# A change to a kernel

A Trainium2 kernel in raw Bass. Each change is traced through the code before it is run; then its result is given, and at the end why.

## The inputs

From the reference program:

~~~python
D_MODEL = 1024
BATCH = 1
SEQ = 256
DEPTH = 2
N_MIXERS = 2
N_META = 16
N_HEADS = 16
QK_NOPE_DIM = 64
QK_ROPE_DIM = 32
QK_HEAD_DIM = QK_NOPE_DIM + QK_ROPE_DIM
V_HEAD_DIM = 64
Q_LORA_RANK = 384
KV_LORA_RANK = 256
ROPE_THETA = 10000.0
Q_BLOCK = 128
POOL_WINDOWS = (2, 4, 8, 16)
N_POOL_GROUPS = len(POOL_WINDOWS)
POOL_GROUP_DIM = D_MODEL // N_POOL_GROUPS
D_FF = 2816
CONV_WIDTH = 3
NORM_EPS = 1e-6
N_MLA_LAYERS = len(range(0, DEPTH, N_MIXERS))
N_POOL_LAYERS = DEPTH - N_MLA_LAYERS
DEPTH_2 = 1
GLA_HEADS = 4
GLA_DK = 64
GLA_DV = 128
GLA_QK_DIM = GLA_HEADS * GLA_DK
GLA_V_DIM = GLA_HEADS * GLA_DV
GATE_RANK = 16
GATE_NORMALIZER = 16.0
CHUNK = 64
CONV_DIM = 512
IN_SPLITS = (GLA_QK_DIM, GLA_QK_DIM, GLA_V_DIM, GLA_V_DIM, GATE_RANK, CONV_DIM, CONV_DIM, CONV_DIM)
IN_DIM = sum(IN_SPLITS)
MIX_DIM = GLA_V_DIM + CONV_DIM
FFN_HIDDEN = int(math.ceil(8 * D_MODEL / 3 / 256) * 256)
PLE_DIM = 256
_drawn_inputs = setup_inputs
def setup_inputs(seed=0):
    out = dict(first_inputs(seed))
    for name, value in second_inputs(seed + 1).items():
        if name != "x":
            out[name + "_2"] = value
    return out
def setup_inputs(seed=0):
    import zlib
    import numpy as np
    out = dict(_drawn_inputs(seed))
    spreads = {}
    factors = {'ffn_conv_b': 4.541, 'b_gate_2': 7.221, 'gn_g_2': 7.096, 'ln2_g_2': 3.187, 'ln3_g_2': 8.0}
    for name, (base, spread) in spreads.items():
        noise = np.random.default_rng([zlib.crc32(name.encode()), seed]).standard_normal(out[name].shape)
        drawn = base * np.exp(spread * noise) if base else spread * noise
        out[name] = __import__('jax').numpy.asarray(drawn.astype(out[name].dtype))
    for name, factor in factors.items():
        out[name] = (out[name] * factor).astype(out[name].dtype)
    return out
~~~

## The kernel

This version passes the check below. Parts that the changes do not touch are left out, as marked.

~~~python
from contextlib import ExitStack
import numpy as np
import concourse.bass as bass
from concourse import mybir
F32 = mybir.dt.float32
F32R = mybir.dt.float32r
BF16 = mybir.dt.bfloat16
I32 = mybir.dt.int32
ALU = mybir.AluOpType
ACT = mybir.ActivationFunctionType
AX = mybir.AxisListType.X
BY_SQRT = ("a0", "cq", "ck", "a1", "post0", "f0", "fpost0", "post1", "fpost1", "out")
LOOPED = ("e", "fpost0", "fpost1")
P = 128
D = 1024
DC = D // P
META, SEQ = 16, 256
T1 = META + SEQ
HISTORY = 2
FF = 2816
FC = FF // P
NH, NOPE, ROPE, VD = 16, 64, 32, 64
# ... lines 23 to 32 left out
SCALE = float(NOPE + ROPE) ** -0.5
# ... lines 34 to 41 left out
SLOT = 24 * P
# ... lines 43 to 48 left out
NORM_BANK, R_BANK = 6, 7
# ... lines 50 to 52 left out
PIECES = DC // 2
# ... lines 54 to 61 left out
OVER_D, OVER_Q, OVER_KV, OVER_HEAD = range(4)
# ... lines 63 to 89 left out
FIRST_UNIT, FIRST_BLOCK, UNITS, BLOCKS = {}, {}, [], []
for _name, _units, _tiles, _blocks, _eng in STREAM:
    FIRST_UNIT[_name], FIRST_BLOCK[_name] = len(UNITS), len(BLOCKS)
    for _u in range(_units):
        _n, _engs = len(UNITS), _eng
        for _b in range(_blocks):
            _eng = _engs[_b % len(_engs)]
            _bank = BANKS[_name][_b] if _name in BANKS else WO_BANKS[_u][_b] if _name == "wo" else (3 * (_n % 2) + _b) % 6
            BLOCKS.append(dict(unit=_n, eng=_eng, bank=_bank,
                               freed=1 + sum(1 for x in BLOCKS if x["eng"] == _eng)))
        UNITS.append(dict(name=_name, u=_u, tiles=_tiles, first=len(BLOCKS) - _blocks, blocks=_blocks))
        _eng = _engs
BY_NAME = {s[0]: s for s in STREAM}
for _i, _x in enumerate(BLOCKS):
# ... lines 104 to 110 stand in the diff
def pool_counts(n):
    first = n
    while first > 0 and not pool_share(first - 1):
        first -= 1
    return n - first + 1
def vector_cols(n):
    if not pool_share(n):
        return UNITS[n]["tiles"] * P
    return UNITS[n]["tiles"] * P // 3 if UNITS[n]["name"] == "uqn" else (3 * UNITS[n]["tiles"] // 4) * P
class Steps:
    def __init__(self, engine, sem, marks):
        self.engine, self.sem, self.marks = engine, sem, marks
# ... lines 123 to 130 left out
    def step(self, name=None):
        self.n += 1
        if name is not None:
            self.marks[name] = (self.engine, self.n, self.label if self.i is not None else None)
        return self.sem, 1
    def now(self):
        return self.sem, self.n if self.i is None else self.i * self.stride + self.n
def program(nc, dram, marks, final):
    ctx = ExitStack()
    with ctx:
# ... lines 141 to 145 left out
        def done(name, i=None):
            engine, n, loop = marks.get(name, ("scalar", 1, None))
            stride = marks.get(("stride", engine, loop), 1)
            if final and name not in marks:
                raise KeyError(name)
            if isinstance(i, tuple):
                i, n = i[0], n - i[1] * stride
            return step_sems[engine], n if i is None else i * stride + n
        products = sem("products")
        high_parts, low_parts_v, low_parts_g = sem("high_parts"), sem("low_parts_v"), sem("low_parts_g")
        freed = {"v": sem("freed_v"), "a": sem("freed_a")}
        loaded = [sem("weights_loaded_0"), sem("weights_loaded_1")]
# ... lines 158 to 166 left out
        raw = [sb(f"raw{s}", [P, SLOT]) for s in range(2)]
        wh = [sb(f"w_high{s}", [P, SLOT], F32R) for s in range(2)]
        wl = [sb(f"w_low{s}", [P, SLOT], F32R) for s in range(2)]
# ... lines 170 to 174 left out
        uh = sb("u_high", [P, DC, T1], F32R)
        ul = sb("u_low", [P, DC, T1], F32R)
        acc = sb("acc", [P, 1, 3 * P])
# ... lines 178 to 192 left out
        Q = sb("q_heads", [P, NH, T1], stack=mla)
        K = sb("k_heads", [P, NH, T1], stack=mla)
# ... lines 195 to 234 left out
        bank = [ctx.enter_context(nc.psum_tensor(f"bank{b}", [P, 512], F32)) for b in range(8)]
# ... lines 236 to 242 left out
        def pcol(name, j=0, n=1):
            return par[:, bass.ds(PCOLS[name] + j, n)]
        flat = lambda t: t.rearrange("p a t -> p (a t)")
        first_weights, first_u = flat(K[:, :, :]), Q[:, 0:DC, :]
# ... lines 247 to 250 left out
        def first_pieces():
            w = UNITS[0]["tiles"] * P // PIECES
            return [slice(p * w, (p + 1) * w) for p in range(PIECES)]
        @block.sync
        def _(sp):
            sp.dma_start(par[:, 0:DC], dram["par"][:, 0:DC]).then_inc(gains_in, 16)
            for p, cols in enumerate(first_pieces()):
                sp.dma_start(h[:, 2 * p:2 * p + 2, :], dram["h0"][:, 2 * p:2 * p + 2, :]).then_inc(h_in[p], 16)
                sp.dma_start(first_weights[:, cols], dram["w_dq"][0, :, cols])\
                    .then_inc(loaded[0] if p == PIECES - 1 else pieces_in[p], 16)
            sp.dma_start(ident[:, :], dram["ident"]).then_inc(ident_in, 16)
            def slot_free(n, shared=True):
                sp.wait_ge(high_parts, n - 1)
                sp.wait_ge(low_parts_v, n - 1)
                if shared:
                    sp.wait_ge(low_parts_g, n - 1)
            def q_rope_out(q4):
                sp.wait_ge(*done(f"q rope {q4}"))
                sp.wait_ge(freed["v"], BLOCKS[FIRST_BLOCK["uqr"] + q4]["freed"])
# ... lines 270 to 273 left out
            for name, units, tiles, _, _ in STREAM:
                n0, cols, src = FIRST_UNIT[name], tiles * P, dram["w_" + name]
                if units < 8:
                    for u in range(units):
# ... lines 278 to 282 left out
                        if n == 2:
                            sp.wait_ge(loaded[0], 16)
# ... lines 285 to 291 left out
                        sp.dma_start(dst, from_).then_inc(loaded[n % 2], 16)
                        if name == "uv":
                            sp.wait_ge(*done("k rope full"))
                            sp.dma_start(K[64:P, :, :], kr[64:P, :].unsqueeze(1).to_broadcast([64, NH, T1]))\
                                .then_inc(k_rope_in, 16)
                        if name == "uv":
                            q_rope_out(0)
                        if name == "wo" and u == 0:
                            for q4 in range(1, 4):
                                q_rope_out(q4)
                        if n == 1:
                            for dst, src_ in ((par[:, DC:NPAR], dram["par"][:, DC:NPAR]),
# ... lines 304 to 310 stand in the diff
                    with sp.Fori(0, (units - apart) // 2) as i:
                        for k in range(apart, apart + 2):
                            n = 2 * i + (n0 + k)
                            slot_free(n, pool_share(n0 + k - 2))
                            sp.dma_start(raw[(n0 + k) % 2][:, 0:cols], src[2 * i + k, :, :])\
                                .then_inc(loaded[(n0 + k) % 2], 16)
                if name == "down0":
# ... lines 318 to 320 left out
                    sp.wait_ge(*done(f"x full 0 {FC}"))
# ... lines 322 to 332 left out
        def first_half(n):
            return vector_cols(n) // P // 2 * P
# ... lines 335 to 347 left out
        def _(pe):
            S = Steps("tensor", step_sems["tensor"], marks)
            def parts_ready(n, i=None):
                at = n + 1 if i is None else 2 * i + (n + 1)
                pe.wait_ge(high_parts, at)
                pe.wait_ge(low_parts_v, at)
# ... lines 354 to 360 left out
            def three(out, hi, lo, rhi, rlo, start, stop):
                nc.tensor.matmul(out, hi, rhi, start=start, stop=False)
                nc.tensor.matmul(out, hi, rlo, start=False, stop=False)
                return nc.tensor.matmul(out, lo, rhi, start=False, stop=stop)
            def weights(n, j):
                return wh[n % 2][:, j * P:(j + 1) * P], wl[n % 2][:, j * P:(j + 1) * P]
            def unit(n, T, xs, chunk_ready=None, middle=None, i=None, order=None, first_low=None, between={}):
                U = UNITS[n]
                nb, kc = U["blocks"], U["tiles"] // U["blocks"]
                if first_low is not None:
                    pe.wait_ge(*done(first_low))
                elif n > 0:
                    parts_ready(n, i)
                for b in range(nb):
                    bank_free(U["first"] + b, i, 2 * nb)
                for at, k in enumerate(order or range(kc)):
                    high_ready, low_ready = chunk_ready if isinstance(chunk_ready, tuple) else (chunk_ready, None)
                    if high_ready is not None:
                        high_ready(k)
                    if middle is not None and at == kc // 2:
                        middle()
                    if first_low is not None and k * nb * P == first_half(n):
                        parts_ready(n)
                    if at in between:
                        between[at]()
                    out = [bank[BLOCKS[U["first"] + b]["bank"]][:, 0:T] for b in range(nb)]
                    if low_ready is not None:
                        for b in range(nb):
                            hi, lo = weights(n, k * nb + b)
                            nc.tensor.matmul(out[b], hi, xs[0][:, k, 0:T], start=at == 0, stop=False)
                            nc.tensor.matmul(out[b], lo, xs[0][:, k, 0:T], start=False, stop=False)
                        low_ready(k)
                    for b in range(nb):
                        hi, lo = weights(n, k * nb + b)
                        if low_ready is not None:
                            last = nc.tensor.matmul(out[b], hi, xs[1][:, k, 0:T], start=False, stop=at == kc - 1)
                        else:
                            last = three(out[b], hi, lo, xs[0][:, k, 0:T], xs[1][:, k, 0:T], at == 0, at == kc - 1)
                        if at == kc - 1:
                            last.then_inc(products, 1)
            def whole_unit(n, T, h_ready):
                U = UNITS[n]
# ... lines 403 to 410 left out
                        last = nc.tensor.matmul(bank[BLOCKS[U["first"] + b]["bank"]][:, 0:T], whole(n)[:, tile], h[:, k, 0:T],
                                                start=k == 0, stop=k == kc - 1)
# ... lines 413 to 419 left out
                    nc.tensor.matmul(bank[BLOCKS[b]["bank"]][:, 0:T1], whole(n)[:, 0:P], whole(n)[:, 0:T1], start=True, stop=True)
            def blocks_in_turn(n, T, operands, kc, first_low=None, first=0, middle=None, between={}):
                U = UNITS[n]
# ... lines 423 to 438 left out
            def norm_sums(name, after, squares, last_chunk=False, over_what=None, late=(DC - 1,)):
                n, sums = len(squares), bank[NORM_BANK]
                what = over_what or [OVER_D] * n
                pe.wait_ge(*done(*after) if isinstance(after, tuple) else done(after))
                if over_what is not None:
                    nc.tensor.matmul(sums[:, 0:n], eps_w[:, :], ones[:, 0:n], start=True, stop=False,
                                     skip_group_check=True)
                for c, x in enumerate(squares):
                    last = nc.tensor.matmul(sums[0:x.shape[1], c:c + 1], x, over[:, what[c]:what[c] + 1],
                                            start=over_what is None and c == 0,
                                            stop=not last_chunk and c == n - 1, skip_group_check=True)
                for k in late if last_chunk else ():
                    if k == DC - 1:
                        last_sums(name, n)
                    else:
                        chunk_sums(name, n, k)
                if not last_chunk:
                    last.then_inc(*S.step(f"{name} sums"))
# ... lines 457 to 467 left out
            def norm_rows(name, outs, first=0, signal=None):
                pe.wait_ge(*done(f"{name} inverse"))
                w = norm_height(name)
                for c, out in enumerate(outs):
                    unit_rows = ident if name in BY_SQRT else row_ident
                    last = nc.tensor.matmul(out, ny[0:w, first + c:first + c + 1].to_broadcast([w, P]),
                                            unit_rows[0:w, 0:out.shape[1]], start=True, stop=True)
                last.then_inc(*S.step(signal or f"{name} rows"))
# ... lines 476 to 480 left out
                    nc.tensor.matmul(bank[BLOCKS[b]["bank"]][:, 0:T1], wh[n % 2][:, 0:P], wh[n % 2][:, 0:T1],
                                     start=True, stop=True)
# ... lines 483 to 489 left out
                    nc.tensor.matmul(bank[BLOCKS[b]["bank"]][:, 0:P], ones[:, :], ones[:, :], start=True, stop=True)
            def token_rows(b, n, at=0):
                return [bank[b][:, at + t0:at + t0 + w] for t0, w in token_tiles(n)]
            def latent_rows(b, at=0):
                return [bank[b][:, at + t0:at + t0 + n] for t0, n in TILES]
            def u_ready(name):
                def wait(c):
                    i, k = (c // 2, c % 2) if name == "e" and c < DC - 2 else (None, c)
                    pe.wait_ge(*done(f"{name} u high {k}", i))
                    pe.wait_ge(*done(f"{name} u low {k}", i))
                return wait
# ... lines 501 to 503 left out
            def squares(a, n):
                return [acc[:, a, t0:t0 + w] for t0, w in token_tiles(n)]
            def ffn_up(l, T, sums_name):
                n0 = FIRST_UNIT[f"up{l}"]
                us = (uh, ul)
                if l == 0:
                    whole_unit(n0, T, lambda k: pe.wait_ge(*done(f"f0 h {k}")))
# ... lines 511 to 518 stand in the diff
            def ffn_down(l, T):
                n0 = FIRST_UNIT[f"down{l}"]
                def x_ready(j):
# ... lines 522 to 524 left out
                unit(n0, T, (xh, xl), x_ready)
                unit(n0 + 1, T, (xh, xl), first_low=f"first high {l} {FC - 1} low" if l < 2 else None)
                ahead = 2 if l < 2 else 0
                with pe.Fori(0, (DC - 2 - ahead) // 2) as i:
                    for k in range(2):
                        unit(n0 + 2 + k, T, (xh, xl), i=i)
                if l < 2:
                    name, n = f"fpost{l}", -(-T // P)
                    unit(n0 + DC - 2, T, (xh, xl))
                    unit(n0 + DC - 1, T, (xh, xl), None,
                         lambda: norm_sums(name, (f"{name} acc 1", (DC - 4) // 2), squares(0, T), True, late=(DC - 2,)))
                    keep_busy_early(n0 + DC)
# ... lines 537 to 552 stand in the diff
                if k == DC - 1:
# ... lines 554 to 562 stand in the diff
                pe.wait_ge(*done(f"latent squares {j}"))
                sums = bank[NORM_BANK]
                nc.tensor.matmul(sums[:, 0:3], eps_w[:, :], ones[:, 0:3], start=True, stop=False, skip_group_check=True)
# ... lines 566 to 569 left out
            unit(n + 1, T1, (uh, ul), u_ready("a0"), first_low="second unit low",
                 between={6: lambda: latent_sums("cq", 0, OVER_Q), 7: lambda: norm_rows("cq", latent_rows(R_BANK))})
# ... lines 572 to 596 left out
            def head_scores(g):
# ... lines 598 to 600 left out
                pe.wait_ge(freed["a"], BLOCKS[FIRST_BLOCK["uk"] + (5, 7, 7)[min(g, 2)]]["freed"])
# ... lines 602 to 650 left out
            def out_chunks(chunks, u=0):
                n = FIRST_UNIT["wo"] + u
                for k in chunks:
                    if k == 0:
                        parts_ready(n)
                        pe.wait_ge(*done(f"exp {NH - 2 + u}"))
                    att_ready(k)
                    for b in range(2):
                        hi, lo = weights(n, k * 2 + b)
                        last = three(bank[BLOCKS[UNITS[n]["first"] + b]["bank"]][:, 0:T1], hi, lo,
                                     uh[:, k, 0:T1], ul[:, k, 0:T1], k == 0, k == DC - 1)
                        if k == DC - 1:
                            last.then_inc(products, 1)
            def att_ready(k):
                pe.wait_ge(*done(f"att out {k} high"))
                pe.wait_ge(*done(f"att out {k} low"))
# ... lines 667 to 674 stand in the diff
                    pair_values((s - 4) // 2)
                if s < NH + 2:
                    head_transposes(s - 2)
# ... lines 678 to 680 left out
            n = FIRST_UNIT["wo"]
            unit(n + 2, T1, (uh, ul))
# ... lines 683 to 742 left out
                    last = nc.tensor.matmul(bank[BLOCKS[b]["bank"]][:, t0:t0 + WIN_COLS[t]],
                                            pz[0:nt_, t, c * P:(c + 1) * P],
                                            wm[0:nt_, g, WIN_AT[t]:WIN_AT[t] + WIN_COLS[t]],
                                            start=t == 0, stop=t == len(QT) - 1, skip_group_check=True)
# ... lines 747 to 770 left out
            def p_products_kept(k):
# ... lines 772 to 801 left out
            us = (uh, ul)
# ... lines 803 to 860 left out
            for u in range(3):
                unit(FIRST_UNIT["wout"] + u, T, (xh, xl), mix_ready if u == 0 else None,
                     first_low="second output unit low" if u == 1 else None)
# ... lines 864 to 882 left out
        def _(act):
            S = Steps("scalar", step_sems["scalar"], marks)
            def high(n, i=None, first=None, middle=None):
                cols, U = UNITS[n]["tiles"] * P, UNITS[n]
                at = 16 * (n // 2 + 1)
                act.wait_ge(loaded[n % 2], at if i is None else 16 * i + at)
                if n >= 2:
                    at = through(n - 2)
                    act.wait_ge(products, at if i is None else i * 2 * UNITS[n - 2]["blocks"] + at)
                split = first_half(n) if first else 0
                if first:
                    nc.scalar.activation(wh[n % 2][:, 0:split], raw[n % 2][:, 0:split], ACT.Copy).then_inc(*S.step(first))
                if middle:
                    middle()
                nc.scalar.activation(wh[n % 2][:, split:cols], raw[n % 2][:, split:cols], ACT.Copy).then_inc(high_parts, 1)
            def whole_half(n, gain):
# ... lines 899 to 901 left out
                for k in range(DC // 2):
                    cs = slice(k * width, (k + 1) * width)
# ... lines 904 to 924 left out
            def load_table(func):
                nc.scalar.activation(warm[:, :], ident[:, 0:1], func).then_inc(*S.step())
# ... lines 927 to 939 left out
            def ffn_up(l, T, conv, skip=0):
# ... lines 941 to 945 left out
                def turn(j, place, before):
                    k, i = place
                    n = n0 + (j if i is None else 2 + int(k[1]))
                    U = UNITS[n]
                    def conv_parts():
                        if before is not None:
                            act.wait_ge(*done(f"x full {l} {k}", i))
                        for hf in range(2):
                            B = BLOCKS[U["first"] + hf]
                            act.wait_ge(freed["v"], B["freed"] if i is None else 4 * i + B["freed"])
                            nc.scalar.activation(cv[:, hf, 0:T], ur[:, hf, 2 + skip:2 + skip + T], ACT.Identity,
                                                 bias=pcol(f"cb{l}", hf * FC + j),
                                                 scale=pcol(f"cw{l}", (2 * 2 + hf) * FC + j))\
# ... lines 959 to 994 left out
            nc.scalar.activation(warm[:, :], ones[:, 0:1], ACT.Sqrt).then_inc(*S.step())
            act.wait_ge(gains_in, 16)
# ... lines 997 to 1009 stand in the diff
            n = FIRST_UNIT["dq"]
            high(n + 2)
            def latent_squares(js):
                for j in js:
                    b = FIRST_BLOCK["dq"] + j
                    act.wait_ge(freed["v"], BLOCKS[b]["freed"])
                    nc.scalar.activation(latent_sq[j], m[:, j, :], ACT.Square).then_inc(*S.step(f"latent sq {j}"))
            def latents_high(js, between={}):
# ... lines 1018 to 1026 left out
            def uqn_high(i):
                if i == 0:
                    act.wait_ge(loaded[(n + 3) % 2], 16 * ((n + 3) // 2 + 1))
                    act.wait_ge(products, through(n + 1))
                to, of = (some_blocks(t[(n + 3) % 2], *UQN_PARTS[i]) for t in (wh, raw))
                nc.scalar.activation(to, of, ACT.Copy).then_inc(*(S.step(f"uqn high {i}") if i < 3 else (high_parts, 1)))
# ... lines 1033 to 1037 left out
            nc.scalar.activation(mask_b[:, :], cmask[:, :], ACT.Copy).then_inc(*S.step())
            nc.scalar.activation(ident_b[:, :], ident[0:96, 0:96], ACT.Copy).then_inc(*S.step("bf16 mask"))
            def heads_out(name, dst, blocks):
                for b in blocks:
                    block_done(FIRST_BLOCK[name] + b)
                    src = bank[BLOCKS[FIRST_BLOCK[name] + b]["bank"]]
                    nc.scalar.activation(dst[0:64, 2 * b, :], src[0:64, 0:T1], ACT.Copy).then_inc(*S.step())
                    nc.scalar.activation(dst[0:64, 2 * b + 1, :], src[64:128, 0:T1], ACT.Copy)\
# ... lines 1046 to 1048 left out
            heads_out("uqn", Q, range(4, 6))
            latents_high(range(QC, QC + KC))
            high(FIRST_UNIT["uqn"] + 2)
# ... lines 1052 to 1061 stand in the diff
                    if g >= 2:
# ... lines 1063 to 1068 stand in the diff
                    for t, src in enumerate((X[0:96, 0:96], X[0:96, 96:288], Y[0:80, 0:T1])):
                        nq, at, w = QT[t][1], (0, 96, 288)[t], src.shape[1]
                        step = S.step(f"exp {s}")
                        nc.scalar.activation(Pp[0:nq, s % 3, at:at + w], src, ACT.Exp, bias=nb[0:nq, s % 2, t:t + 1],
                                             scale=SCALE, accum_out=sm[0:nq, s % 3, t:t + 1]).then_inc(*step)
# ... lines 1074 to 1091 left out
            for c in range(DC):
                act.wait_ge(*done(f"f0 h {c}"))
# ... lines 1094 to 1097 left out
            for c in range(DC):
                act.wait_ge(*done(f"a1 h {c}"))
                u_high("a1", c, T1, 0, "mix_pre1")
                if c in (4, 5):
                    if c == 4:
                        act.wait_ge(p_in, 16)
                    nc.scalar.activation(xh[:, 4 + c, 0:SEQ], cv[:, c - 4, 0:SEQ], ACT.Copy).then_inc(*S.step(f"p high {c - 4}"))
            act.wait_ge(p_weights_in, 16)
            for half in range(2):
                cs = slice(half * DC * P, (half + 1) * DC * P)
                nc.scalar.activation(p_wh[:, cs], p_raw[:, cs], ACT.Copy).then_inc(*S.step(f"p weights high {half}"))
            rms("a1", 3)
            act.wait_ge(*done("a1 1/rms"))
            for half, t in ((0, 0), (0, 2), (1, 1)):
                b, nt_ = FIRST_BLOCK["pool"] + half * len(QT) + t, QT[t][1]
                block_done(b)
                nc.scalar.activation(pz[0:nt_, t, half * 512:(half + 1) * 512], bank[BLOCKS[b]["bank"]][0:nt_, :],
                                     ACT.Copy, scale=nr[0:nt_, t:t + 1]).then_inc(freed["a"], 1)
            n = FIRST_UNIT["pool"]
            for c in range(DC):
                b = FIRST_BLOCK["pool"] + 2 * len(QT) + c
                block_done(b)
                nc.scalar.activation(post1_square(c), bank[BLOCKS[b]["bank"]][:, 0:T1], ACT.Square,
                                     scale=pcol("pool_scale", c)).then_inc(*S.step(f"post1 sq {c}"))
# ... lines 1122 to 1163 left out
            def conv_y_high(j):
                act.wait_ge(*done(f"conv y {j}"))
                nc.scalar.activation(xh[:, 4 + j, 0:T], xf[:, 0:T], ACT.Copy).then_inc(*S.step(f"conv y high {j}"))
# ... lines 1167 to 1185 left out
            act.wait_ge(freed["v"], BLOCKS[FIRST_BLOCK["gin_g"] + 3]["freed"])
# ... lines 1187 to 1189 left out
            for pair in range(2):
                src = bank[6 + pair][:, :]
                nc.scalar.activation(m[:, 4 + 2 * pair:6 + 2 * pair, 0:T], src.rearrange("p (a t) -> p a t", a=2),
                                     ACT.Copy).then_inc(*S.step())
# ... lines 1194 to 1202 left out
            high(n + 11, first="second output unit", middle=lambda: conv_tap(3))
            conv_y_high(3)
            for u in range(4):
                n = FIRST_UNIT["wout"] + u
                if u < 3:
                    high(n + 2)
                for c in range(2 * u, 2 * u + 2):
# ... lines 1210 to 1216 stand in the diff
                S.enter("down2", i)
                for k in range(2):
                    high(n0 + k + 2, i)
# ... lines 1220 to 1226 left out
            for u in range(4):
# ... lines 1228 to 1230 left out
                def gate(b):
                    c = 2 * u + b
                    act.wait_ge(freed["v"], BLOCKS[FIRST_BLOCK["pgate"] + c]["freed"])
# ... lines 1234 to 1255 left out
        def _(dve):
            S = Steps("vector", step_sems["vector"], marks)
            def low(n, i=None, first=None, middle=None):
                cols, split = vector_cols(n), 0
                if first:
                    split = first_half(n)
                    dve.wait_ge(*done(first, i))
                    nc.vector.tensor_tensor(wl[n % 2][:, 0:split], raw[n % 2][:, 0:split],
                                            wh[n % 2][:, 0:split].bitcast(F32), ALU.subtract)\
                        .then_inc(*S.step(f"{first} low"))
                if middle:
                    middle()
                dve.wait_ge(high_parts, n + 1 if i is None else 2 * i + (n + 1))
                nc.vector.tensor_tensor(wl[n % 2][:, split:cols], raw[n % 2][:, split:cols],
                                        wh[n % 2][:, split:cols].bitcast(F32), ALU.subtract).then_inc(low_parts_v, 1)
# ... lines 1271 to 1321 left out
                nc.vector.tensor_tensor(out, bank[BLOCKS[b]["bank"]][:, 0:T], rows[:, 0:T], ALU.mult)\
# ... lines 1323 to 1325 left out
            def add_post(name, nxt, gain, T, t0, unit):
# ... lines 1327 to 1331 left out
                def scale(c):
# ... lines 1333 to 1346 left out
                half, cols, at = first_half(unit), vector_cols(unit), unit % 2
# ... lines 1348 to 1430 left out
            nc.vector.memset(acc[:, :, :], EPS_SHARE).then_inc(*S.step("constants"))
            dve.wait_ge(gains_in, 16)
# ... lines 1433 to 1447 stand in the diff
                for j in js:
                    scaled(m[:, j, :], FIRST_BLOCK["dq"] + j, (freed["v"], 1), T1)
            def add_latent_squares(js):
                for j in js:
# ... lines 1452 to 1454 left out
                    nc.vector.tensor_tensor(latent_sq[to], latent_sq[to], latent_sq[j], ALU.add)\
                        .then_inc(*S.step(f"latent squares {to}"))
            def latents_out(js, rows_ready, r):
                dve.wait_ge(*done(rows_ready))
                for j in (*js, None):
                    if j is not None:
                        nc.vector.tensor_tensor(m[:, j, :], m[:, j, :], r, ALU.mult).then_inc(*S.step(f"latent {j}"))
                    if j != js[0]:
# ... lines 1463 to 1465 left out
                        nc.vector.scalar_tensor_tensor(lat_l[:, c, :], m[:, c, :], g, lat_h[:, c, :].bitcast(F32),
                                                       ALU.mult, ALU.subtract).then_inc(*S.step(f"c u low {c}"))
# ... lines 1468 to 1487 left out
            def uqn_low(i):
                if i < 3:
                    dve.wait_ge(*done(f"uqn high {i}"))
                else:
                    dve.wait_ge(high_parts, n + 1)
                to, of, minus = (some_blocks(t[n % 2], *UQN_PARTS[i]) for t in (wl, raw, wh))
                nc.vector.tensor_tensor(to, of, minus.bitcast(F32), ALU.subtract)\
                    .then_inc(*(S.step(f"uqn low {i}") if i < 3 else (low_parts_v, 1)))
# ... lines 1496 to 1519 left out
                    nc.vector.tensor_tensor(m[:, 4 * hf + q4, :], bank[BLOCKS[b]["bank"]][:, 0:T1], rope[:, hf, :],
                                            ALU.mult).then_inc(*signal)
            low(6)
            def keep_values(i):
                half, t = i // 3, i % 3
                b, nq = FIRST_BLOCK["uv"] + i, QT[t][1]
                block_done(b)
                nc.vector.tensor_copy(V[0:nq, t, half * 512:(half + 1) * 512], bank[BLOCKS[b]["bank"]][0:nq, :])\
                    .then_inc(freed["v"], 1)
            def att_low(pair):
# ... lines 1530 to 1535 stand in the diff
                if s == NH + 1:
                    low(FIRST_UNIT["wo"] + 1)
                if s < NH:
# ... lines 1539 to 1541 left out
                        nc.vector.reduce_max(mx[0:QT[t][1], p, t:t + 1], src, AX).then_inc(*S.step())
                    dve.wait_ge(*S.now())
                    nc.vector.tensor_scalar(nb[:, p, :], mx[:, p, :], -SCALE, None, ALU.mult)\
# ... lines 1545 to 1553 stand in the diff
                    if g >= 2:
                        dve.wait_ge(*done(f"values {g - 2}"))
                    nc.vector.tensor_copy(PT[0:96, g % 2, T1:T1 + 176], bank[5][0:96, 0:176]).then_inc(*S.step())
                    nc.vector.tensor_copy(PT[0:80, g % 2, 448:528], bank[5][0:80, 176:256])\
                        .then_inc(*S.step(f"transposed b {g}"))
                if 1 <= s <= NH:
                    g, p = s - 1, (s - 1) % 3
                    dve.wait_ge(*done(f"exp {g}"))
                    if g >= 3:
                        dve.wait_ge(*done(f"probs {g - 3}"))
# ... lines 1564 to 1571 stand in the diff
            n = FIRST_UNIT["up0"]
            dve.wait_ge(high_parts, n + 1)
            by_chunk = lambda t: t[:, UNITS[n]["tiles"] * P // 2:UNITS[n]["tiles"] * P].rearrange("p (k c) -> p k c", k=DC // 2)
            nc.vector.tensor_tensor(by_chunk(whole(n)), by_chunk(raw[n % 2]),
                                    pcol("ffn_pre0", DC // 2, DC // 2).unsqueeze(2)
                                    .to_broadcast([P, DC // 2, UNITS[n]["blocks"] * P]), ALU.mult).then_inc(low_parts_v, 1)
# ... lines 1578 to 1581 left out
            def scale_post0(c):
                if c >= 3:
                    dve.wait_ge(*done(f"f0 h {c - 3}"))
                nc.vector.tensor_tensor(normed[c % 3], m[:, c, 0:T1], bank[R_BANK][:, 0:T1], ALU.mult)\
                    .then_inc(*S.step(f"post0 normed {c}"))
            def add_post0(c):
                dve.wait_ge(*done(f"post0 normed {c}"))
                nc.vector.tensor_tensor(h[:, c, :], h[:, c, :], normed[c % 3], ALU.add).then_inc(*S.step(f"f0 h {c}"))
# ... lines 1590 to 1596 left out
            dve.wait_ge(*done("f0 next high"))
            half, cols, at = first_half(n + 1), vector_cols(n + 1), (n + 1) % 2
            nc.vector.tensor_tensor(wl[at][:, 0:half], raw[at][:, 0:half], wh[at][:, 0:half].bitcast(F32), ALU.subtract)\
                .then_inc(*S.step("f0 next low"))
            for c in range(DC // 2):
                u_low("f0", c, T1, 0, "ffn_pre0")
            norm("f0", tiles_of(T1))
            dve.wait_ge(high_parts, n + 2)
            nc.vector.tensor_tensor(wl[at][:, half:cols], raw[at][:, half:cols], wh[at][:, half:cols].bitcast(F32), ALU.subtract)\
                .then_inc(low_parts_v, 1)
# ... lines 1607 to 1611 left out
            dve.wait_ge(*done("p weights high 0"))
            nc.vector.tensor_tensor(p_wl[:, 0:DC * P], p_raw[:, 0:DC * P], p_wh[:, 0:DC * P].bitcast(F32), ALU.subtract)\
                .then_inc(*S.step("p weights low 0"))
# ... lines 1615 to 1619 left out
                nc.vector.tensor_scalar(pz[0:nt_, t, half * 512:(half + 1) * 512], bank[BLOCKS[b]["bank"]][0:nt_, :],
                                        nr[0:nt_, t:t + 1], None, ALU.mult).then_inc(freed["v"], 1)
# ... lines 1622 to 1628 left out
                nc.vector.tensor_scalar(m[:, c, :], bank[BLOCKS[b]["bank"]][:, 0:T1], psg[:, c:c + 1], None, ALU.mult)\
# ... lines 1630 to 1643 left out
                nc.vector.scalar_tensor_tensor(gq[:, pair * T:(pair + 1) * T], bank[BLOCKS[b + 1 + pair]["bank"]][:, 0:T],
                                               float(GDK) ** -0.5, rows[:, 0:T], ALU.mult, ALU.mult)\
# ... lines 1646 to 1717 left out
            def conv_low(j, half):
                at, split, cols = (n + 6 + j) % 2, first_half(n + 6 + j), vector_cols(n + 6 + j)
                dve.wait_ge(high_parts, n + 7 + j)
                cs, signal = (slice(split, cols), (low_parts_v, 1)) if half else (slice(0, split), S.step(f"conv unit {j} low"))
# ... lines 1722 to 1773 left out
            for head in range(GH):
                dve.wait_ge(*done(f"gla mix high {head}"))
                nc.vector.tensor_tensor(xl[:, head, 0:T], m[:, 4 + head, 0:T], xh[:, head, 0:T].bitcast(F32),
                                        ALU.subtract).then_inc(*S.step(f"gla mix low {head}"))
            conv_in(3)
            low(n + 11, None, "second output unit", lambda: (conv_y(3), conv_y_low(3)))
            def add_block(c, b, i=None, stride=0):
                block_done(b, i, stride)
                nc.vector.tensor_tensor(h[:, c, META:T1], h[:, c, META:T1], bank[BLOCKS[b]["bank"]][:, 0:T], ALU.add)\
                    .then_inc(freed["v"], 1)
            for u in range(4):
                for c in range(2 * u, 2 * u + 2):
# ... lines 1786 to 1794 stand in the diff
                S.enter("down2", i)
                for k in range(2):
# ... lines 1797 to 1832 left out
        def _(pool):
            S = Steps("pool", step_sems["pool"], marks)
            def low(n, i=None):
                if not pool_share(n):
                    return
                at = slice(vector_cols(n), UNITS[n]["tiles"] * P)
                pool.wait_ge(high_parts, n + 1 if i is None else 2 * i + (n + 1))
                nc.gpsimd.tensor_tensor(wl[n % 2][:, at], raw[n % 2][:, at], wh[n % 2][:, at].bitcast(F32),
                                        ALU.subtract).then_inc(low_parts_g, pool_counts(n))
            def clear(after, start=EPS_SHARE):
                pool.wait_ge(*done(f"{after} sums"))
                nc.gpsimd.memset(acc[:, 0, 0:T1], start).then_inc(*S.step())
            def add_square(name, c, T, ready, a=0, k=None):
                label = c if k is None else k
                pool.wait_ge(*ready)
                if name in SQUARES_IN_M and name not in ("f0", "out"):
                    pool.wait_ge(*done(f"{name} u low {c}"))
                pool.wait_ge(*S.now())
                step = S.step(f"{name} acc {label}")
                x = m[:, c, 0:T] if name in SQUARES_IN_M else post1_square(c) if name == "post1" else sq[:, label % 2, 0:T]
                nc.gpsimd.tensor_tensor(acc[:, a, 0:T], acc[:, a, 0:T], x, ALU.add).then_inc(*step)
# ... lines 1854 to 1862 stand in the diff
                n0, b0, name = FIRST_UNIT[f"down{l}"], FIRST_BLOCK[f"down{l}"], f"fpost{l}"
                with pool.Fori(0, (DC - 2) // 2) as i:
# ... lines 1865 to 1896 left out
            pool.wait_ge(*done("p weights high 1"))
            nc.gpsimd.tensor_tensor(p_wl[:, DC * P:2 * DC * P], p_raw[:, DC * P:2 * DC * P],
                                    p_wh[:, DC * P:2 * DC * P].bitcast(F32), ALU.subtract).then_inc(*S.step("p weights low 1"))
# ... lines 1900 to 1948 left out
def _layout(x):
# ... lines 1950 to 1964 left out
    cols = []
# ... lines 1966 to 1996 left out
    par.update(q_norm=f("mla_q_norm")[0], kv_norm=f("mla_kv_norm")[0], pool_scale=f("pool_scale")[0],
               ln1=f("ln1_g_2")[0], ln2=f("ln2_g_2")[0], ln3=f("ln3_g_2")[0], lnf=f("lnf_g_2"),
               b_gate=f("b_gate_2")[0], conv2=f("conv_w_2")[0], gn=f("gn_g_2")[0])
# ... lines 2000 to 2021 left out
def kernel(**inputs):
# ... lines 2023 to 2026 left out
    for final in (False, True):
        nc = bacc.Bacc("TRN2", target_bir_lowering=False, num_devices=1)
        dram = {name: nc.dram_tensor(f"{name}_dram", a.shape, mybir.dt.from_np(a.dtype), kind="ExternalInput").ap()
                for name, a in arrays.items()}
        dram["out"] = nc.dram_tensor("out_dram", (P, DC, SEQ), F32, kind="ExternalOutput").ap()
# ... lines 2032 to 2035 left out
~~~

## The check

Each version is built for the chip and then run in the instruction-level simulator with its race detector on. The run must end, and the outputs must be finite and agree with the reference within bounds. A version can fail by a data race, a semaphore race, a deadlock, NaN or inf, wrong values, a read of memory that it has not written, or a refusal by the build. The simulator fills memory that was never written with NaN and refuses most reads of bytes that still belong to an earlier tile.

## Change 1, to the kernel above

~~~diff
--- before.py
+++ after.py
@@ -104,7 +104,9 @@
     _x["before"] = next((j for j in range(_i - 1, -1, -1) if BLOCKS[j]["bank"] == _x["bank"]), None)
 def pool_share(n):
     if UNITS[n]["name"] == "wo":
-        return UNITS[n]["u"] < 2
+        return UNITS[n]["u"] == 1
+    if UNITS[n]["name"] == "up2":
+        return UNITS[n]["u"] > 1
     return UNITS[n]["name"] not in ("dq", "dkv", "dkr", "uqn", "uqr", "uk", "uv", "up0", "down0", "up1", "down1",
                                                                "gin_k", "gin_v", "gin_g", "gin_c", "wout",
                                                                "down2", "pgate")
@@ -304,7 +306,7 @@
                                               (rope[:, :, :], dram["rope"]), (cmask[:, :], dram["cmask"])):
                                 sp.dma_start(dst, src_).then_inc(tables_in, 16)
                 else:
-                    apart = 4 if not pool_share(n0 + 2) else 2 if not pool_share(n0 - 1) else 0
+                    apart = 4 if pool_share(n0) != pool_share(n0 + 2) or not pool_share(n0 + 2) else 2 if not pool_share(n0 - 1) else 0
                     for u in range(apart):
                         slot_free(n0 + u, pool_share(n0 + u - 2))
                         sp.dma_start(raw[(n0 + u) % 2][:, 0:cols], src[u, :, :]).then_inc(loaded[(n0 + u) % 2], 16)
@@ -511,8 +513,9 @@
                 else:
                     unit(n0, T, us, high_then_low(sums_name))
                 norm_sums(sums_name, f"{sums_name} acc {DC - 2}", squares(0, T), True)
-                unit(n0 + 1, T, us, p_products_kept if l == 1 else u_ready("f0") if l == 0 else None, lambda: norm_rows(sums_name, token_rows(R_BANK, T)),
-                     first_low=f"{sums_name} next low" if l < 2 else None)
+                unit(n0 + 1, T, us, p_products_kept if l == 1 else u_ready("f0") if l == 0 else None, None if l == 2 else lambda: norm_rows(sums_name, token_rows(R_BANK, T)),
+                     first_low=f"{sums_name} next low",
+                     between={DC - 2: lambda: norm_rows(sums_name, token_rows(R_BANK, T))} if l == 2 else {})
                 with pe.Fori(0, (FC - 2) // 2) as i:
                     for k in range(2):
                         unit(n0 + 2 + k, T, us, i=i)
@@ -537,16 +540,17 @@
                     last_sums(name, n)
                     keep_busy(n0 + DC, 4)
             pe.wait_ge(*done("ones"))
-            for _ in range(11):
+            for _ in range(9):
                 nc.tensor.matmul(bank[R_BANK][:, 0:P], ones[:, :], ones[:, :], start=True, stop=True)
             pe.wait_ge(*done("constants"))
             n = FIRST_UNIT["dq"]
             for k in range(DC):
                 if k == DC - 2:
-                    pe.wait_ge(loaded[0], 16)
                     parts_ready(n)
-                    norm_sums("a0", f"a0 acc {DC - 2}", squares(0, T1), True)
-                elif k < DC - 2:
+                    norm_sums("a0", f"a0 acc {DC - 1}", squares(0, T1))
+                if k >= DC - 2:
+                    u_ready("a0")(k)
+                else:
                     if k % 2 == 0:
                         pe.wait_ge(pieces_in[k // 2], 16)
                     pe.wait_ge(*done(f"a0 u {k}"))
@@ -554,9 +558,12 @@
                     pe.wait_ge(ident_in, 16)
                     norm_rows("a0", token_rows(R_BANK, T1))
                 for b in range(3):
-                    tile = slice((3 * k + b) * P, (3 * k + b + 1) * P)
-                    last = nc.tensor.matmul(bank[BLOCKS[b]["bank"]][:, 0:T1], first_weights[:, tile], first_u[:, k, :],
-                                            start=k == 0, stop=k == DC - 1)
+                    out = bank[BLOCKS[b]["bank"]][:, 0:T1]
+                    if k >= DC - 2:
+                        last = three(out, *weights(n, 3 * k + b), uh[:, k, :], ul[:, k, :], False, k == DC - 1)
+                    else:
+                        tile = slice((3 * k + b) * P, (3 * k + b + 1) * P)
+                        nc.tensor.matmul(out, first_weights[:, tile], first_u[:, k, :], start=k == 0, stop=False)
                     if k == DC - 1:
                         last.then_inc(products, 1)
             def latent_sums(name, j, what):
@@ -667,8 +674,8 @@
             for s in range(2, NH + 3):
                 if s + 1 < NH:
                     head_scores(s + 1)
-                if s == 2:
-                    pe.wait_ge(freed["v"], BLOCKS[FIRST_BLOCK["uv"] + 5]["freed"])
+                if s == 2 or s == 4:
+                    pe.wait_ge(freed["v"], BLOCKS[FIRST_BLOCK["uv"] + s + 1]["freed"])
                 if s >= NH - 1:
                     out_chunks(((0, 1), (2, 3), (4, 5), (6,))[s - NH + 1])
                 if s >= 4 and s % 2 == 0:
@@ -997,13 +1004,17 @@
             for p in range(PIECES):
                 c = 2 * p
                 act.wait_ge(h_in[p], 16)
-                nc.scalar.activation(first_u[:, c, :], h[:, c, :], ACT.Copy, scale=pcol("mix_pre0", c))\
-                    .then_inc(*(S.step(f"a0 u {c}") if p < PIECES - 1 else (high_parts, 1)))
+                if p < PIECES - 1:
+                    nc.scalar.activation(first_u[:, c, :], h[:, c, :], ACT.Copy, scale=pcol("mix_pre0", c))\
+                        .then_inc(*S.step(f"a0 u {c}"))
                 for k in (c, c + 1):
                     square("a0", k, h[:, k, :], T1, S.step(f"a0 sq {k}"))
                 for k in (c, c + 1):
                     nc.scalar.activation(uh[:, k, :], h[:, k, :], ACT.Copy, scale=pcol("mix_pre0", k))\
                         .then_inc(*S.step(f"a0 u high {k}"))
+            cols = first_pieces()[PIECES - 1]
+            act.wait_ge(loaded[0], 16)
+            nc.scalar.activation(wh[0][:, cols], first_weights[:, cols], ACT.Copy).then_inc(high_parts, 1)
             high(1, first="second unit", middle=lambda: rms("a0", 3))
             act.wait_ge(tables_in, 48)
             act.wait_ge(ident_in, 16)
@@ -1052,10 +1063,10 @@
             heads_out("uqn", Q, range(6, 8))
             high(FIRST_UNIT["uqn"] + 3)
             heads_out("uk", K, range(8))
-            high(FIRST_UNIT["wo"])
+            load_table(ACT.Exp)
             for s in range(NH + 4):
-                if s == NH:
-                    high(FIRST_UNIT["wo"] + 1)
+                if s == 2:
+                    high(FIRST_UNIT["wo"])
                 if 3 <= s <= NH + 2:
                     g = s - 3
                     act.wait_ge(*done(f"transposes {g}"))
@@ -1063,6 +1074,8 @@
                         act.wait_ge(*done(f"values {g - 2}"))
                     nc.scalar.activation(PT[:, g % 2, 0:T1], bank[4][0:96, 0:T1], ACT.Copy)\
                         .then_inc(*S.step(f"transposed a {g}"))
+                if s == NH:
+                    high(FIRST_UNIT["wo"] + 1)
                 if s < NH:
                     act.wait_ge(*done(f"neg max {s}"))
                     X, Y = bank[s % 2], bank[2 + s % 2]
@@ -1210,7 +1223,7 @@
                     act.wait_ge(freed["v"], BLOCKS[FIRST_BLOCK["wout"] + c]["freed"])
                     u_high("f2", c, T, META, "ln2")
                 if u == 3:
-                    high(n + 2)
+                    high(n + 2, first="f2 next high")
             ffn_up(2, T, False)
             n0, b0 = FIRST_UNIT["down2"], FIRST_BLOCK["down2"]
             with act.Fori(0, (DC - 2) // 2) as i:
@@ -1433,15 +1446,20 @@
             for p in range(PIECES):
                 c = 2 * p + 1
                 dve.wait_ge(h_in[p], 16)
-                nc.vector.tensor_scalar(first_u[:, c, :], h[:, c, :], pcol("mix_pre0", c), None, ALU.mult)\
-                    .then_inc(*(S.step(f"a0 u {c}") if p < PIECES - 1 else (low_parts_v, 1)))
-                for k in range(c - 1, min(c + 1, DC - 1)):
+                if p < PIECES - 1:
+                    nc.vector.tensor_scalar(first_u[:, c, :], h[:, c, :], pcol("mix_pre0", c), None, ALU.mult)\
+                        .then_inc(*S.step(f"a0 u {c}"))
+                for k in (c - 1, c):
                     dve.wait_ge(*done(f"a0 sq {k}"))
                     dve.wait_ge(*S.now())
                     nc.vector.tensor_tensor(acc[:, 0, 0:T1], acc[:, 0, 0:T1], m[:, k, :], ALU.add)\
                         .then_inc(*S.step(f"a0 acc {k}"))
                 for k in (c - 1, c):
                     u_low("a0", k, T1, 0, "mix_pre0")
+            cols = first_pieces()[PIECES - 1]
+            dve.wait_ge(high_parts, 1)
+            nc.vector.tensor_tensor(wl[0][:, cols], first_weights[:, cols], wh[0][:, cols].bitcast(F32), ALU.subtract)\
+                .then_inc(low_parts_v, 1)
             norm("a0", tiles_of(T1))
             low(1, None, "second unit", lambda: keep_rows("a0", T1))
             def latents_in(js):
@@ -1530,6 +1548,12 @@
                 dve.wait_ge(*done(f"att out {pair} high"))
                 nc.vector.tensor_tensor(ul[:, pair, :], bank[6 + pair % 2][:, 0:T1], uh[:, pair, :].bitcast(F32),
                                         ALU.subtract).then_inc(*S.step(f"att out {pair} low"))
+            def first_wo_low(i):
+                n = FIRST_UNIT["wo"]
+                cs = slice(i * 2 * P, (i + 1) * 2 * P)
+                dve.wait_ge(high_parts, n + 1)
+                nc.vector.tensor_tensor(wl[n % 2][:, cs], raw[n % 2][:, cs], wh[n % 2][:, cs].bitcast(F32), ALU.subtract)\
+                    .then_inc(*(S.step() if i < DC - 1 else (low_parts_v, 1)))
             for s in range(NH + 4):
                 for i in ((0,), (1,), (2, 3))[s] if s < 3 else ():
                     keep_values(i)
@@ -1545,9 +1569,6 @@
                         .then_inc(*S.step(f"neg max {s}"))
                 if s >= NH and s % 2 == 0:
                     att_low((s - 6) // 2)
-                if s == 2:
-                    keep_values(4)
-                    keep_values(5)
                 if 3 <= s <= NH + 2:
                     g = s - 3
                     dve.wait_ge(*done(f"transposes {g}"))
@@ -1564,8 +1585,11 @@
                     nc.vector.reciprocal(rc[:, p, :], sm[:, p, :]).then_inc(*S.step(f"row inverse {g}"))
                 if 6 <= s < NH and s % 2 == 0:
                     att_low((s - 6) // 2)
-                if s == 1:
-                    low(FIRST_UNIT["wo"])
+                if s == 2:
+                    keep_values(4)
+                    keep_values(5)
+                if 4 <= s < 12:
+                    first_wo_low(s - 4)
             att_low(NH // 2 - 1)
             for u in range(2):
                 low(FIRST_UNIT["wo"] + u + 2)
@@ -1786,9 +1810,18 @@
                     add_block(c, FIRST_BLOCK["wout"] + c)
                     if u == 3:
                         u_low("f2", c, T, META, "ln2")
-                low(FIRST_UNIT["wout"] + u + 2)
+                if u < 3:
+                    low(FIRST_UNIT["wout"] + u + 2)
                 for c in range(2 * u, 2 * u + 2) if u < 3 else ():
                     u_low("f2", c, T, META, "ln2")
+            n = FIRST_UNIT["up2"] + 1
+            half, cols = first_half(n), vector_cols(n)
+            dve.wait_ge(*done("f2 next high"))
+            nc.vector.tensor_tensor(wl[n % 2][:, 0:half], raw[n % 2][:, 0:half], wh[n % 2][:, 0:half].bitcast(F32), ALU.subtract)\
+                .then_inc(*S.step("f2 next low"))
+            dve.wait_ge(high_parts, n + 1)
+            nc.vector.tensor_tensor(wl[n % 2][:, half:cols], raw[n % 2][:, half:cols], wh[n % 2][:, half:cols].bitcast(F32),
+                                    ALU.subtract).then_inc(low_parts_v, 1)
             ffn_up(2, T, False, "f2")
             n0, b0 = FIRST_UNIT["down2"], FIRST_BLOCK["down2"]
             with dve.Fori(0, (DC - 2) // 2) as i:
@@ -1854,9 +1887,11 @@
             def up_lows(l):
                 n0 = FIRST_UNIT[f"up{l}"]
                 if pool_share(n0 + 2):
-                    with pool.Fori(0, (FC - 2) // 2) as i:
-                        for k in range(2):
-                            low(n0 + k + 2, i)
+                    for k in range(2, 4):
+                        low(n0 + k)
+                    with pool.Fori(0, (FC - 4) // 2) as i:
+                        for k in range(4, 6):
+                            low(n0 + k, i)
                 for j in range(FC - 2, FC):
                     low(n0 + j + 2)
             def down(l, T):
~~~

### Trace

1. The hunks in order.
- `pool_share`: `wo` unit 0 and `up2` units 0 and 1 lose their Pool share. This touches `vector_cols`, `pool_counts` and `low_parts_g`.
- Sync: `apart` becomes 4 for `up2`.
- PE `ffn_up`: for l = 2, unit n0+1 starts on "f2 next low", and its norm rows move to `between` 6.
- PE start: 9 dummies. Chunks 6 and 7 of dq use `wh[0]`, `wl[0]`, `uh`, `ul`. The norm sums wait for "a0 acc 7".
- PE heads: the wait on uv+5 splits into uv+3 at s=2 and uv+5 at s=4.
- ACT start: no `first_u` for chunk 6, and a new copy into `wh[0]`.
- ACT heads: `load_table(Exp)`, `high(wo)` at s=2, and `high(wo+1)` after the transposed copy.
- ACT wout: "f2 next high".
- DVE: start, `first_wo_low`, `keep_values(4)` and `(5)` later, and a hand-written low of up2+1.
- Pool: `up_lows` peels two units.

2. Does `low_parts_g` still equal n+1 after each shared unit? `pool_counts(wo+1)` now walks back over wo+0 and the earlier unshared units, so it adds one more and the total is wo+2. For up2+2 it walks back over up2+1, up2+0, wout, gin_c, gin_g, gin_v and gin_k, and the total is up2+3. Next, up2+3 adds 1. Inside the loop k=4 and k=5 each add a constant 1, which is right because their predecessors are shared. Left in the loop, k=2 would have added its large count every trip. The peel prevents that.

3. Trips: k=2,3 peeled, then `(FC - 4) // 2` = 9 trips. i=0 gives 4,5; i=4 gives 12,13; i=8 gives 20,21. That covers 2..21. The tail calls `low` for n0+22 and n0+23, which are down2 units and return. No unit is skipped or doubled.

4. Sync for up2: `pool_share(n0)` is False and `pool_share(n0 + 2)` is True, so `apart` is 4. u=2 and u=3 pass `pool_share` of n0 and n0+1, both False, so they await `low_parts_v` alone, which covers all their columns. The loop passes k-2 = 2,3, both shared, for 9 trips up to unit 21. With `apart` 0 or 2 the loop flag would have been taken from an unshared unit. Down2's first two loads pass True for the last up2 units. The body of `parts_ready` after its two printed waits is left out. Unit dq is unshared and calls it, so a `low_parts_g` wait there would have to depend on the share.

5. DQ weights: 24 tiles × 128 / 4 = 768 columns per piece, so piece 3 is columns 2304..3071, tiles 18..23. PE reads tiles 3k+b for k=6,7, which are 18..23. ACT writes exactly those columns of `wh[0]` after `loaded[0]` ≥ 16. DVE writes the same columns of `wl[0]` after `high_parts` ≥ 1. PE's `parts_ready(0)` asks for 1 and 1. Each semaphore still gets one increment for unit 0, since the old increments on `first_u` 6 and 7 were removed.

6. Is the dropped PE wait on `loaded[0]` needed? PE no longer reads piece 3 of `first_weights`; its chunks 0..5 are covered by `pieces_in[0..2]`. Could unit 2's DMA satisfy ACT's wait for 16? Sync waits for `loaded[0]` ≥ 16 before n == 2, so that load cannot supply the first 16.

7. Activations: `u_ready("a0")(6)` gives i=None, k=6, and waits "a0 u high 6" and "a0 u low 6", both printed. `first_u` 0..5 are written by ACT (0,2,4) and DVE (1,3,5) with their "a0 u" marks. In PSUM, k=0 starts each bank, chunks 6 and 7 pass start False, and stop falls at k=7. The PSUM page says a matmul without `first_mm` accumulates where the bit is set, and all columns 0:272 were set by k=0. `three` gets seven positional arguments in the right order.

8. Norm sums: `norm_sums` without `last_chunk` gives stop on the last column and marks "a0 sums". DVE now adds k=7 into `acc` and marks "a0 acc 7" after "a0 sq 7". It reads `m[:, 7, :]`. The body of `square` is left out, but DVE reads chunks 0..6 from `m` in the same form. Each square is counted once, since the separate last-chunk matmul is gone.

9. Is there a cycle at the start? PE at k=6 needs ACT's `wh[0]` copy and DVE's `wl[0]` subtract. ACT reaches its copy before `rms`. DVE reaches its subtract before `norm`. Neither needs the sums. PE then gives the sums, ACT does `rms`, DVE does `norm`, and the rows follow at k=7. No cycle.

10. K and Q are reused as `first_weights` and `first_u`. DVE's read of K ends before `low_parts_v` = 1, PE waits on that before dq's products, and the head copies follow much later products. The aliases are ordered. ACT's `high(2)` overwrites `wh[0]` after `products` through unit 0, which covers the new PE reads.

11. Heads: transposes 0 at PE s=2 write banks 4 and 5, but the wait is only for uv+3. Are uv 4 and 5 in those banks? The BANKS table is left out. Scores 0 use banks 0 and 2 with only `keep_values(0)` ahead of their max on DVE, and scores 1 use banks 1 and 3 with only value 1 added. So likely at least four uv blocks sit in 4..7. Blocks 2 and 3 in 4 and 5, with 4 and 5 in 6 and 7, fits, because pair outputs use `bank[6 + pair % 2]`, first at s=4. There uv+5 is awaited before `pair_values(0)`, which also covers V. The exact table stays unseen.

12. Does DVE's later `keep_values(4)` stall? At s=2 DVE first awaits "exp 1". PE needs only uv+3 for transposes 0, and blocks 2,3 are kept at the top of s=2. PE's wait at s=4 is met at the end of DVE s=2. The `freed["v"]` order 0..5 is unchanged.

13. `first_wo_low`: s=4..11 gives i=0..7, each 256 columns, so 2048 = 16 tiles, equal to `vector_cols(wo)` now. The last one increments `low_parts_v`, before `low(wo+1)` at s=17. PE needs it at s=15. DVE s=4 waits for ACT's `high(wo)` at s=2, which needs the load of wo's weights and the products of wo-2. Sync cannot refill `raw` before `low_parts_v` reaches wo+1. Every slice is ordered.

14. `high(wo+1)` at s=16 now follows the transposed copy of head 13. DVE awaits it at s=17, and PE's unit 1 is later. `load_table(Exp)` reads `ident` after `ident_in` and writes only `warm`.

15. F2: up2 = wout+4, so ACT's `n + 2` at u=3 is up2+1, matching DVE's n. The half is 1024 columns. PE's k=4 gives 4·2·128 = 1024, where `parts_ready` runs. "f2 next low" is marked once. DVE's lows for u<3 cover wout+2, wout+3 and up2+0, then up2+1 by hand: one increment each. The rows at chunk 6 wait for "f2 inverse". ACT and DVE finish both halves of unit n0+1 before `ffn_up`, so that wait can be met.

16. No fault follows from the printed lines. The riskiest access is transposes 0 writing banks 4 and 5 after the weaker wait. It closes on `BLOCKS[FIRST_BLOCK["uv"] + s + 1]["freed"]` with the bank order inferred in step 11. The second is PE's read of `wl[0]`, closed by `parts_ready(n)`. The forecast is a pass, with the left-out tables as the remaining doubt.

Verdict before the run: it passes the check (chance of passing: 83 in 100).

### Result

The version passed the check. It also gave the right result on a Trainium2 chip.

## Why change 1 passed

A near version failed with a data race:

~~~text
RaceCondition: Single-core race (core 0)
WRITE(raw1) without proper synchronization with prior op READ(raw1) which is Pool instruction #132, but this WRITE is only synchronized with Pool instructions through #131. The current op is SDMA packets on HWDGE queue of SP (qSPDynamicHW) engines 0,1,2,3,4,5,6,7,8,9,10,11,12,13,14,15 (#143 on engine 0).
Prior Instruction I-8711 :  PL TensorTensor wait:S[high_parts]>=R[Pool_tmp_8708] out=[dt.float32r@w_low1_set+1536:[[3072, 128], [1, 512]]] in=[dt.float32@raw1_set+1536:[[3072, 128], [1, 512]], dt.float32@w_high1_set+1536:[[3072, 128], [1, 512]]] op=AluOpType.subtract  update:S[low_parts_g]++1
[cut]
~~~

From that version to this one:

~~~diff
--- before.py
+++ after.py
@@ -1888,7 +1888,9 @@
                 n0 = FIRST_UNIT[f"up{l}"]
                 if pool_share(n0 + 2):
-                    with pool.Fori(0, (FC - 2) // 2) as i:
-                        for k in range(2):
-                            low(n0 + k + 2, i)
+                    for k in range(2, 4):
+                        low(n0 + k)
+                    with pool.Fori(0, (FC - 4) // 2) as i:
+                        for k in range(4, 6):
+                            low(n0 + k, i)
                 for j in range(FC - 2, FC):
                     low(n0 + j + 2)
~~~

The easiest place to break is the count in `low_parts_g`. `pool_share` now leaves `up2` units 0 and 1 unshared, so Pool's increment for unit n0+2 is `pool_counts(n)`. That covers units 0 and 1, the four `wout` units and itself: at least 7.

The constant is right once. The lines that keep it right are `for k in range(2, 4): low(n0 + k)` before the loop, with only k = 4, 5 inside `pool.Fori(0, (FC - 4) // 2)`. Each of those adds 1 over 9 trips.

The near version kept n0+2 in `pool.Fori(0, (FC - 2) // 2)`, so the large constant was added every trip. From the second trip, the even-k subtract alone lifts the semaphore past what `slot_free` asks for the next, odd-k unit. The sync queue may then refill that slot while Pool still reads it.

The message fits. The write to `raw1` is ordered only through Pool #131. The read is #132, a subtract on 512 columns from 1536 with `update:S[low_parts_g]++1`, which is the shape of a shared 16-tile unit. It is likely unit n0+5 or a later odd-k one; the message does not name it. The rule comes from the code: a loop body's increment is one constant, and `slot_free` reads the total as a unit count.

The trace in hindsight. The forecast was right. Steps 2 and 3 decided it: step 2 says that, left in the loop, "k=2 would have added its large count every trip", which is the near version's fault, and step 3 counts the 9 trips over units 4 to 21.

Step 4 is false in "await `low_parts_v` alone": `slot_free` also waits `high_parts` at n - 1; only `low_parts_g` is skipped.

Step 11 rested on the left-out BANKS table and a guess at the `uv` banks. Steps 4 and 8 leaned on the unseen bodies of `parts_ready` and `square`. The pass settles for the simulator that transposes 0 may follow the `uv`+3 wait, and that `parts_ready` and `square` work as assumed. The correct result on the chip agrees.

To carry over. When units are dropped from an engine's share and its semaphore catches up by a computed increment, find the first unit that carries the catch-up and check that it runs once, outside any hardware loop whose body repeats one constant.
